# A change to a kernel

A Trainium2 kernel in raw Bass. Each change is traced through the code before it is run; then its result is given, and at the end why.

## The inputs

From the reference program:

~~~python
D_MODEL = 1024
BATCH = 1
SEQ = 512
DEPTH = 2
GRID_W = 64
CTX_LEN = 256
HEAD_DIM = 64
GLA_HEADS = 4
NA_HEADS = 6
SWA_HEADS = 6
SWA_KV_HEADS = 2
GLA_W = GLA_HEADS * HEAD_DIM
NA_W = NA_HEADS * HEAD_DIM
SWA_W = SWA_HEADS * HEAD_DIM
SWA_KV_W = SWA_KV_HEADS * HEAD_DIM
MIX_WIDTH = GLA_W + NA_W + SWA_W
GLA_RANK = 16
GLA_TAU = 16.0
GLA_CHUNK = 64
NA_KH = 8
NA_KW = 16
NA_QW = 16
NA_CB = NA_KW + NA_QW
SWA_WINDOW = 128
SWA_BLOCK = 128
ROPE_THETA = 10000.0
NORM_EPS = 1e-6
D_FF = -(-8 * D_MODEL // (3 * 256)) * 256
IN_SPLITS = (GLA_W, GLA_W, GLA_W, GLA_W, GLA_RANK, GLA_RANK, NA_W, NA_W, NA_W, SWA_W, SWA_KV_W, SWA_KV_W)
IN_WIDTH = sum(IN_SPLITS)
D_MIX = D_MODEL
ATT_HEADS = 8
ATT_HEAD_DIM = 64
ATT_WIDTH = ATT_HEADS * ATT_HEAD_DIM
MLSTM_HEADS = 4
MLSTM_HEAD_DIM = 128
MLSTM_WIDTH = MLSTM_HEADS * MLSTM_HEAD_DIM
Q_RANK = 256
N_IDX_HEADS = 8
IDX_DIM = 64
INDEX_TOPK = 256
Q_BLOCK = 128
MLSTM_CHUNK = 64
CONV_WIDTH = 4
EPS = 1e-6
IN_COLS = sum(IN_SPLITS_2)
def setup_inputs(seed=0):
    out = dict(first_inputs(seed))
    for name, value in second_inputs(seed + 1).items():
        if name != "x":
            out[name + "_2"] = value
    return out
def setup_inputs(seed=0):
    import zlib
    import numpy as np
    out = dict(_drawn_inputs(seed))
    spreads = {}
    factors = {'gla_norm': 3.992,
     'na_rpb': 24.297,
     'swa_sink': 64.0,
     'conv_b_2': 22.198,
     'b_igate_2': 64.0,
     'mlstm_out_norm_2': 4.411,
     'q_latent_norm_2': 5.448,
     'attn_out_norm_2': 5.861,
     'ffn_norm_post_2': 2.776}
    for name, (base, spread) in spreads.items():
        noise = np.random.default_rng([zlib.crc32(name.encode()), seed]).standard_normal(out[name].shape)
        drawn = base * np.exp(spread * noise) if base else spread * noise
        out[name] = jnp.asarray(drawn.astype(out[name].dtype))
    for name, factor in factors.items():
        out[name] = (out[name] * factor).astype(out[name].dtype)
    return out
~~~

## The kernel

This version passes the check below. Parts that the changes do not touch are left out, as marked.

~~~python
from contextlib import ExitStack
import numpy as np
import concourse.bass as bass
from concourse import mybir
F32 = mybir.dt.float32
F32R = mybir.dt.float32r
I32 = mybir.dt.int32
ALU = mybir.AluOpType
ACT = mybir.ActivationFunctionType
AX = mybir.AxisListType.X
PT = 128
D = 1024
KD = D // PT
CTX_T, LAT_T = 2, 4
NT = CTX_T + LAT_T
TOK = NT * PT
FF = 2816
KF = FF // PT
NEG = -1.0e30
TAKEN = -3.0e38
EPS = 1e-6
HD = 64
W1 = 2848
G_Q, G_K, G_V, G_G, G_Z = 0, 256, 512, 768, 1024
N_Q, N_K, N_V = 1056, 1440, 1824
S_Q, S_K, S_V = 2208, 2592, 2720
GLA_H, NA_H, SWA_H = 4, 6, 6
CH = 64
NCH = TOK // CH
W2 = 3408
A_C, A_K, A_V, A_KI, A_WI = 0, 256, 768, 1280, 1344
M_Q, M_K, M_V, M_O, M_I, M_F = 1352, 1864, 2376, 2888, 3400, 3404
ATT_H, ML_H = 8, 4
TOPK = 128
C_ID, C_TRI, C_TRIF, C_ONE, C_SW, C_CAU, C_ROPE, C_FREQ, C_SEL = 0, 128, 640, 768, 896, 1280, 1792, 2048, 2080
C_N = 2080 + 512
SC_N = 14080
H_N = NT * D
P_N = NT * W1
UNIT = 1024
LAND = 4
PARTS = [(0, 8), (8, 15), (15, 22)]
XN = 6144
YB = 8192
ROWN = 15000
# ... lines 46 to 48 left out
ROUND = 12582912.0
# ... lines 50 to 81 left out
    def __init__(self, ps, filled, emptied):
        self.ps, self.filled, self.emptied = ps, filled, emptied
        self.past, self.count = [], {"a": 0, "d": 0}
    def _next(self, by):
        g = len(self.past)
        self.count[by] += 1
        self.past.append((by, self.count[by]))
        return g
    def fill(self, pe, by):
        g = self._next(by)
        if g >= 8:
            who, n = self.past[g - 8]
            pe.wait_ge(self.emptied[who], n)
        return self.ps[g % 8]
    def empty(self, eng, by, mine):
        g = self._next(by)
        if by != mine:
            return None
        eng.wait_ge(self.filled, g + 1)
        return self.ps[g % 8]
    def filled_so_far(self):
        return len(self.past)
    def emptied_by(self, who):
        return self.count[who]
    def share(self, eng):
        g = self._next("d")
        eng.wait_ge(self.filled, g + 1)
        return self.ps[g % 8]
    def all_emptied(self, eng):
        for who in "ad":
            if self.count[who]:
                eng.wait_ge(self.emptied[who], self.count[who])
def layer(nc, T, w, sems, second, with_ctx, nxt, start_loads=()):
    X, P, SC, WR, CN, GB, SM = T["X"], T["P"], T["SC"], T["W"], T["C"], T["G"], T["SM"]
    PS = T["PS"]
    S = sems
    R = 1 if second else 2
    W = W2 if second else W1
    CW = W // 8
    T0 = CTX_T if second else 0
    O0 = 0 if with_ctx else CTX_T
    IN_T, OUT_T = range(T0, NT), range(O0, NT)
    PW = P[:, 0:(NT - T0) * W].rearrange("p (t n) -> p t n", n=W)
    def pr(t, a, n):
        return PW[:, t - T0, a:a + n]
    XV = X.rearrange("p (t n) -> p t n", n=D)
    HH, HL = (T[n].rearrange("p (k n) -> p k n", k=KD) for n in ("h_high", "h_low"))
    GH, GL = (T[n + ("_2" if second else "_1")].rearrange("p (k n) -> p k n", k=8) for n in ("hidden_high", "hidden_low"))
    ROWS = SC[:, 2 * H_N:2 * H_N + 1536]
    TMP = [SC[:, 2 * H_N + 512 * i:2 * H_N + 512 * (i + 1)] for i in range(2)]
    SLM = [P[:, 12288 + 2048 * i:12288 + 2048 * (i + 1)].rearrange("p (k n) -> p k n", k=4) for i in range(2)]
    SC32 = SC[:, 13824:14080].rearrange("p (k m) -> p k m", k=KD)
    BR = P[:, 0:1536]
    PO = P[:, 1536:2048]
    XNV = P[:, XN:XN + NT * D].rearrange("p (t n) -> p t n", n=D)
    GOFF = CTX_T * PT if second else 0
    YBV = P[:, YB:YB + LAT_T * D].rearrange("p (t n) -> p t n", n=D)
    GBV = GB.rearrange("p (s r n) -> p s r n", s=2, r=2)
    ident = CN[:, C_ID:C_ID + 128]
    slots = [WR[:, UNIT * i:UNIT * (i + 1)] for i in range(LAND)]
    WH, WL = ([T[n][:, UNIT * i:UNIT * (i + 1)] for i in range(2)] for n in ("weights_high", "weights_low"))
    SG = [P[:, 14336 + 512 * i:14336 + 512 * (i + 1)] for i in range(2)]
    FT = P[:, 15872:16384]
    VR, VT = SM[:, 0:128], SM[:, 128:256]
    MT = SM[:, 272:272 + 32 * R].rearrange("p (s k r) -> p s k r", s=4, r=R)
    AT = SM[:, 336:336 + 16 * R].rearrange("p (s k r) -> p s k r", s=2, r=R)
    ssq, rstd = SM[:, 368:416], SM[:, 416:464]
    nm, rs, rr, fl = SM[:, 464:468], SM[:, 468:472], SM[:, 472:476], SM[:, 476:480]
    DEC = SM[:, 480:528].rearrange("p (d f c) -> p d f c", d=2, f=2)
    SINK = SM[:, 528:534]
    RPR = SM[0:90, 540:571]
    RPT = SM[0:32, 0:128]
    m8 = SM[:, 666:674]
    GIB, GFB = SM[:, 674:678], SM[:, 678:682]
    IG, LF, BC, T16 = (SM[:, 684 + 16 * i:700 + 16 * i].rearrange("p (t h) -> p t h", h=4) for i in range(4))
    WI = SM[:, 748:780].rearrange("p (t h) -> p t h", h=8)
    PF = SM[:, 780:784]
    ones_col = CN[:, C_ONE:C_ONE + 1]
    small = SM[:, 784:912]
    PI32 = T["PI"]
    V_NEXT = 66 if second else 32
# ... lines 163 to 168 left out
    def unit(src, k, n, split=True):
        if split:
            split_of.append(len(weight_units))
        slot = slots[len(weight_units) % LAND]
        dst = slot[0:src.shape[0], 0:n] if k == 1 else slot[:, 0:k * n].rearrange("p (k n) -> p k n", n=n)
        weight_units.append((dst, src, (k, n), split))
    def cols(wt, a, n, k0, k1, split=True):
        unit(wt[:, a:a + n].rearrange("(k p) n -> p k n", p=PT)[:, k0:k1], k1 - k0, n, split)
# ... lines 177 to 188 left out
    for m0, m1 in PARTS:
# ... lines 190 to 193 left out
        for half in range(2):
# ... lines 195 to 199 left out
    def mod_source(w_mod, i):
        return w_mod[512 * (i % 2):512 * (i % 2 + 1), 512 * (i // 2):512 * (i // 2 + 1)].rearrange("(k p) n -> p k n", p=PT)
    def banks():
        return Banks(PS, S["filled"], {"a": S["emptied_act"], "d": S["emptied_dve"]})
    units = []
    if not second:
        QN = SC[:, 0:2304].rearrange("p (f n) -> p f n", n=TOK)
        KN = SC[:, 2304:4608].rearrange("p (f n) -> p f n", n=TOK)
        NB = SC[:, 4608:9984].rearrange("p (h j c) -> p h j c", h=NA_H, j=14)
        SB = [SC[:, 9984 + 776 * i:9984 + 776 * (i + 1)] for i in range(2)]
        PB = [SC[:, 11536 + 768 * i:11536 + 768 * (i + 1)] for i in range(2)]
        RQ = SC[:, 4608:4608 + 1536].rearrange("p (t n) -> p t n", n=384)
        RK = SC[:, 6144:6144 + 1536].rearrange("p (t n) -> p t n", n=256)
        RT = [SC[:, 7680 + 768 * i:7680 + 768 * (i + 1)] for i in range(2)]
        KS = KN[:, 0:2]
        QS = QN
# ... lines 216 to 239 left out
    else:
        QQ = SC[:, 0:4096].rearrange("p (t n) -> p t n", n=1024)
        RT = [SC[:, 4096 + 1024 * i:4096 + 1024 * (i + 1)] for i in range(2)]
        CQ = SC[:, 4096:5120].rearrange("p (k n) -> p k n", k=2)
        KID = SC[:, 6144:6656].rearrange("p (t n) -> p t n", n=128)
        QTT = SC[:, 6656:8704].rearrange("p (f n) -> p f n", n=512)
        QIT = SC[:, 8704:10752].rearrange("p (f n) -> p f n", n=512)
        KTT = SC[:, 10752:12800].rearrange("p (f n) -> p f n", n=512)
        KIT = SC[:, 12800:13312]
        SCO, WK = SC[:, 0:512], SC[:, 512:1024]
        RL = [SC[:, 1024 + 512 * i:1536 + 512 * i] for i in range(2)]
        MK = SC[:, 2048:3328]
        MKO = [0, 128, 384, 768]
        SB = [SC[:, 3328 + 520 * i:3328 + 520 * (i + 1)] for i in range(3)]
        PB = [SC[:, 4888 + 512 * i:4888 + 512 * (i + 1)] for i in range(2)]
        CSN = SC[:, 13312:13568].rearrange("p (t c f) -> p t c f", t=4, c=2)
        ANG = [SC[:, 13568 + 128 * i:13696 + 128 * i] for i in range(3)]
# ... lines 257 to 266 left out
        QK = SC[:, 0:4096].rearrange("p (f n) -> p f n", n=512)
        CP = [SC[:, 4096 + 516 * i:4096 + 516 * (i + 1)] for i in range(2)]
        CT = SC[0:4, 5200:5712]
# ... lines 270 to 284 left out
    if not second:
        QI = SC[:, 0:3072].rearrange("p (d f n) -> p d f n", d=2, f=2)
        KI = SC[:, 3072:6144].rearrange("p (d f n) -> p d f n", d=2, f=2)
        LA = SC[:, 6144:9216].rearrange("p (t n) -> p t n", n=512)
        KE = SC[:, 9216:12288].rearrange("p (t d n) -> p t d n", d=2, n=256)
        SE = SC[:, 9216:12288].rearrange("p (d c f e) -> p d c f e", d=2, c=NCH, f=2)
        EB = [SC[:, 12288 + 768 * i:13056 + 768 * i] for i in range(2)]
        ZT = SC[0:33, 12288:13056]
        WZ = SC[0:33, 13056:13568]
        GN = SC[:, 13824:14080]
        AM = [SC[:, 6144 + 1024 * i:7168 + 1024 * i].rearrange("p (d h n) -> p d h n", d=2, h=4) for i in range(2)]
        MN = SC[:, 9216:12288]
        order = [list(range(NCH)), [3, 2, 1, 0] + list(range(NCH - 1, 3, -1))]
        first = [order[0][0], order[1][0]]
    YF = [A_K, A_K + 128, A_K + 256, A_K + 384, M_Q, M_Q + 128, M_Q + 256, M_Q + 384] if second else \
         [G_Q, G_Q + 128, N_Q, N_Q + 128, N_Q + 256, S_Q, S_Q + 128, S_Q + 256]
    def spans(tt):
        out = []
        if tt[0] < CTX_T:
            out.append((0, CTX_T * PT, R - 1))
        return out + [(CTX_T * PT, LAT_T * PT, 0)]
# ... lines 306 to 311 left out
        def quarter(v):
            n = v.shape[-1] // 512
            return v.rearrange("a (c q n) -> a q c n", q=4, n=PT)[:, q].broadcast_to([32, n, PT])
# ... lines 315 to 336 left out
    with nc.Block() as block:
        @block.tensor
        def _(pe):
            B = banks()
            mine = dict(part=0)
            def next_unit():
                j = len(release)
                _, _, (k, n), split = weight_units[j]
                if not split:
                    pe.wait_ge(S["landed%d" % (j % LAND)], 16 * (j // LAND + 1))
                    return slots[j % LAND][:, 0:k * n].rearrange("p (k n) -> p k n", n=n)
                s_ = n_of[j]
                pe.wait_ge(S["w_low"], s_ + 1)
                return [v[s_ % 2][:, 0:k * n].rearrange("p (k n) -> p k n", n=n) for v in (WH, WL)]
            def used():
                release.append(("filled", B.filled_so_far()))
            def part_used(mm):
                mm.then_inc(S["unit_part"], 1)
                mine["part"] += 1
                release.append(("unit_part", mine["part"]))
            def product(ah, al, tt, off, n, k0, k1, by, ready=None):
                out_banks = {}
                for k in range(k0, k1, 2):
                    kn = min(k + 2, k1)
                    wh, wl = next_unit()
                    if ready:
                        pe.wait_ge(S["emptied_dve"], ready[kn - 1])
                    for i, t in enumerate(tt):
                        if k == k0:
# ... lines 366 to 373 left out
                    if kn == k1:
                        used()
                    else:
                        part_used(mm)
            def turn_norm(which):
                tt = OUT_T if which else IN_T
                pe.wait_ge(S["normed%d" % which], len(tt))
                for f in range(KD):
                    for a, cnt, r in spans(tt):
                        bank = B.fill(pe, "d")
                        for i in range(cnt // PT):
                            mm = pe.transpose(bank[:, i * PT:(i + 1) * PT], XNV[:, a // PT + i, f * PT:(f + 1) * PT], ident)
                        mm.then_inc(S["filled"], 1)
            def turn_columns(src, by, tt=None):
                for a, cnt, r in spans(tt or IN_T):
                    bank = B.fill(pe, by[0])
                    by.append(by.pop(0))
                    for i in range(cnt // PT):
                        mm = pe.transpose(bank[:, i * PT:(i + 1) * PT], src(a // PT + i), ident)
                    mm.then_inc(S["filled"], 1)
# ... lines 394 to 398 left out
            def mod_tile(i, wt):
                bank = B.fill(pe, "d")
                for k in range(4):
                    for q in range(4):
                        mm = pe.matmul(bank[32 * q:32 * q + 32, 0:PT], SC32[:, 4 * (i % 2) + k, :], wt[:, k, q * PT:(q + 1) * PT],
                                       start=(k == 0), stop=(k == 3))
                mm.then_inc(S["filled"], 1)
# ... lines 406 to 446 left out
                def turned(i):
                    u = us[i]
                    nb = len(u["v"])
                    pe.wait_ge(S[name + prob], i + 1)
                    if i >= 1:
                        pe.wait_ge(S[name + "_turned_dve"], i)
                        if n_act(us, i):
                            pe.wait_ge(S[name + "_turned_act"], n_act(us, i))
                    src = (SM2 if mlstm else SB)[i % ns]
                    for j in range(nb):
                        mm = pe.transpose(PS[4 + j // 4][:, (j % 4) * PT:(j % 4 + 1) * PT], src[:, j * PT:(j + 1) * PT], ident)
                    mm.then_inc(S[name + "_turn"], 1)
                def values(i):
                    u = us[i]
                    pe.wait_ge(S[name + "_turned_dve"], i + 1)
                    if n_act(us, i + 1):
                        pe.wait_ge(S[name + "_turned_act"], n_act(us, i + 1))
                    if i >= 2:
                        pe.wait_ge(S[name + "_out"], i - 1)
                    pb = (PB2 if mlstm else PB)[i % 2]
                    for j, (t, c) in enumerate(u["v"]):
                        mm = pe.matmul(PS[6 + i % 2][:, 0:128], pb[:, j * PT:(j + 1) * PT], pr(t, c - u.get("off", 0), 128),
                                       start=(j == 0), stop=(j == len(u["v"]) - 1))
                    mm.then_inc(S[name + "_values"], 1)
# ... lines 471 to 629 left out
            def mod_beside(i):
                if i == 0:
                    pe.wait_ge(S["silu_next"], 1)
                pe.wait_ge(S["mod_landed"], 16 * (i + 1))
                mod_tile(i, SLM[0])
                mod_release.append(B.filled_so_far())
# ... lines 636 to 657 left out
        def _(sp):
            for dst, src in start_loads:
                sp.dma_start(dst, src).then_inc(S["start"], 16)
            for dst, src in small_loads:
                sp.dma_start(dst, src).then_inc(S["small"], 16)
            if start_loads:
                for i in range(24):
                    if i >= 2:
                        sp.wait_ge(S["filled"], first_mod_release[i - 2])
                    sp.dma_start(SLM[i % 2], mod_source(w["w_mod"], i)).then_inc(S["mod_first%d" % (i % 2)], 16)
            for j, (dst, src, _, _) in enumerate(weight_units):
                if j == LAND and z_loads:
                    sp.wait_ge(S["zeroed"], 1)
                    for d_, s_ in z_loads:
                        sp.dma_start(d_, s_).then_inc(S["z_loaded"], 16)
                if j >= LAND:
                    if weight_units[j - LAND][3]:
                        sp.wait_ge(S["w_low"], n_of[j - LAND] + 1)
                    else:
                        name, n = release[j - LAND]
                        sp.wait_ge(S[name], n)
                sp.dma_start(dst, src).then_inc(S["landed%d" % (j % LAND)], 16)
                if nxt and j in beside:
                    i = beside[j]
                    if i == 0:
                        sp.wait_ge(S["mod_room"], 1)
                    else:
                        sp.wait_ge(S["filled"], mod_release[i - 1])
                    sp.dma_start(SLM[0], mod_source(nxt["w_mod"], i)).then_inc(S["mod_landed"], 16)
        @block.gpsimd
        def _(pool):
            if not second:
                pool.wait_ge(S["h_ready"], 1)
                pool.memset(WZ, 0.0).then_inc(S["zeroed"], 1)
                pool.wait_ge(S["zeroed"], 1)
                pool.memset(ZT[32:33, :], 1.0).then_inc(S["z_ones"], 1)
        @block.scalar
        def _(act):
            B = banks()
            steps = [0]
            def step(ins):
                steps[0] += 1
                ins.then_inc(S["act_step"], 1)
                act.wait_ge(S["act_step"], steps[0])
            def copy_out(bank, dst):
                act.activation(dst, bank, ACT.Copy).then_inc(S["emptied_act"], 1)
            nroot = [0]
            nsplit = [0]
            def split():
                s_ = nsplit[0]
                nsplit[0] += 1
                j = split_of[s_]
                _, _, (k, n), _ = weight_units[j]
                act.wait_ge(S["landed%d" % (j % LAND)], 16 * (j // LAND + 1))
                if s_ >= 2:
                    act.wait_ge(S[release[split_of[s_ - 2]][0]], release[split_of[s_ - 2]][1])
                act.activation(WH[s_ % 2][:, 0:k * n], slots[j % LAND][:, 0:k * n], ACT.Copy).then_inc(S["w_high"], 1)
            def modulate(which, tt):
                for f in range(KD):
                    for a, cnt, r in spans(tt):
                        bank = B.share(act)
                        act.activation(HH[:, f, a:a + cnt], bank[:, 0:cnt], ACT.Identity, scale=AT[:, which, f, r:r + 1],
                                       bias=MT[:, 2 * which, f, r:r + 1]).then_inc(S["h_high"], 1)
            def roots(n):
                nroot[0] += 1
                act.wait_ge(S["mean_sq"], nroot[0])
                act.activation(ssq[:, 0:n], ssq[:, 0:n], ACT.Sqrt).then_inc(S["root"], 1)
            def columns(dst, by, tt=None):
                for a, cnt, r in spans(tt or IN_T):
                    bank = B.empty(act, by, "a")
                    if bank is not None:
                        copy_out(bank[:, 0:cnt], dst(a, cnt))
            def attention(name, us, scale, mlstm=False):
                sb, pb = (SB2, PB2) if mlstm else (SB, PB)
                ns = depth(us, mlstm)
                for i in range(len(us) + ns - 1):
                    if i < len(us):
# ... lines 735 to 749 left out
                        else:
                            m = u["n"] + (u["sink"] is not None)
                            act.activation(sb[i % ns][:, 0:m], sb[i % ns][:, 0:m], ACT.Exp, bias=nm[:, c:c + 1],
                                           accum_out=rs[:, c:c + 1]).then_inc(S[name + "_exp"], 1)
                    if i >= ns - 1:
                        k = i - ns + 1
                        nb = len(us[k]["v"])
                        if nb > 4:
                            act.wait_ge(S[name + "_turn"], k + 1)
                            if k >= 2:
                                act.wait_ge(S[name + "_values"], k - 1)
                            act.activation(pb[k % 2][:, 512:128 * nb], PS[5][:, 0:128 * (nb - 4)], ACT.Copy).then_inc(S[name + "_turned_act"], 1)
            def silu_rows(at, event):
                out = SC32.rearrange("p k (m r) -> p k m r", r=len(at))
                for r, v in enumerate(at):
                    ins = act.activation(out[:, :, :, r], VT[:, v:v + 8].unsqueeze(2).broadcast_to([PT, KD, 32 // len(at)]), ACT.Silu)
                ins.then_inc(S[event], 1)
            act.wait_ge(S["vectors"], 1)
            B.empty(act, "d", "a")
            if start_loads:
                silu_rows([V_C, V_CC], "silu_c")
                for _ in range(24):
                    B.empty(act, "d", "a")
            for _ in range(2):
                B.empty(act, "d", "a")
            for s_ in range(2):
                for half in range(2):
                    for r in range(R):
                        bank = B.empty(act, "a", "a")
                        copy_out(bank[:, :], GBV[:, s_, r, half * 512:(half + 1) * 512])
            roots(len(IN_T))
            split()
            modulate(0, IN_T)
            for j in range(8):
                for i in range(4 if j < 7 else 3):
                    split()
                for i, t in enumerate(IN_T):
                    bank = B.empty(act, turn[i % 2], "a")
                    if bank is not None:
                        copy_out(bank[:, 0:CW], pr(t, CW * j, CW))
            if not second:
# ... lines 791 to 804 left out
                for d in (1, 0):
                    for f in range(2):
                        for i, (a, cnt, r) in enumerate(spans(IN_T)):
# ... lines 808 to 810 left out
                            act.activation(EB[0][:, a:a + cnt], bank[:, 0:cnt], ACT.Exp)
                            act.activation(EB[1][:, a:a + cnt], bank[:, 0:cnt], ACT.Exp, scale=-1.0).then_inc(S["emptied_act"], 1)
                        k += 1
                for t in IN_T:
# ... lines 815 to 882 left out
            for f in range(KD):
                for a, cnt, r in spans(OUT_T):
                    bank = B.share(act)
                    act.activation(HH[:, f, a:a + cnt], bank[:, 0:cnt], ACT.Copy).then_inc(S["h_high"], 1)
            for j in range(2):
                for i in range(4 if j == 0 else 3):
                    split()
                for _ in OUT_T:
                    B.empty(act, "d", "a")
            if second:
                roots(LAT_T)
            roots(len(OUT_T))
            split()
            modulate(1, OUT_T)
            if nxt:
                act.wait_ge(S["mod_room"], 1)
                silu_rows([V_NEXT + 8 * i for i in range(n_next)], "silu_next")
            def ahead():
                if nsplit[0] < len(split_of):
                    split()
            q, read = 0, []
            for m0, m1 in PARTS:
                for m in range(m0, m1):
                    ahead()
                    for a, cnt, r in spans(OUT_T):
                        bank = B.empty(act, "a", "a")
                        if q >= 2:
                            act.wait_ge(S["emptied_dve"], read[q - 2])
                        act.activation(SG[q % 2][:, 0:cnt], bank[:, 0:cnt], ACT.Silu).then_inc(S["emptied_act"], 1)
                        q += 1
# ... lines 913 to 915 left out
                        read.append(B.emptied_by("d"))
                    if nxt:
                        B.empty(act, "d", "a")
                for half in range(2):
                    for k in range(m0, m1, 2):
                        ahead()
                    for _ in OUT_T:
                        B.empty(act, "d", "a")
                    if nxt and m1 == KF:
                        B.empty(act, "d", "a")
            if second:
                roots(LAT_T)
        @block.vector
        def _(dve):
            B = banks()
            steps = [0]
            def step(ins):
                steps[0] += 1
                ins.then_inc(S["dve_step"], 1)
                dve.wait_ge(S["dve_step"], steps[0])
            def copy_out(bank, dst):
                dve.tensor_copy(dst, bank).then_inc(S["emptied_dve"], 1)
            nroot = [0]
            def inverse_root(n, width, dst=None):
                dve.tensor_scalar(ssq[:, 0:n], ssq[:, 0:n], 1.0 / width, EPS, ALU.mult, ALU.add).then_inc(S["mean_sq"], 1)
                nroot[0] += 1
                dve.wait_ge(S["root"], nroot[0])
                step(dve.reciprocal(rstd[:, 0:n], ssq[:, 0:n]))
            def square_sums(src, junk, cols_):
                for i in range(len(src)):
                    ins = dve.tensor_tensor_reduce(junk[i], src[i], src[i], 1.0, 0.0, ALU.mult, ALU.add, ssq[:, i:i + 1])
                step(ins)
            def norm(which, tt):
                square_sums([XV[:, t, :] for t in tt], [XNV[:, t, :] for t in tt], None)
                inverse_root(len(tt), D)
                for i, t in enumerate(tt):
                    dve.tensor_scalar(XNV[:, t, :], XV[:, t, :], rstd[:, i:i + 1], None, ALU.mult).then_inc(S["normed%d" % which], 1)
            nsplit, nhigh = [0], [0]
            def split():
                s_ = nsplit[0]
                nsplit[0] += 1
                _, _, (k, n), _ = weight_units[split_of[s_]]
                dve.wait_ge(S["w_high"], s_ + 1)
                dve.tensor_tensor(WL[s_ % 2][:, 0:k * n], slots[split_of[s_] % LAND][:, 0:k * n],
                                  WH[s_ % 2][:, 0:k * n].bitcast(F32), ALU.subtract).then_inc(S["w_low"], 1)
            def after_high():
                bank = B.share(dve)
                nhigh[0] += 1
                dve.wait_ge(S["h_high"], nhigh[0])
                return bank
            def low(f, a, cnt, src):
                dve.tensor_tensor(HL[:, f, a:a + cnt], src, HH[:, f, a:a + cnt].bitcast(F32), ALU.subtract).then_inc(S["emptied_dve"], 1)
            def modulate(which, tt):
                n = 0
                for f in range(KD):
                    for a, cnt, r in spans(tt):
                        bank, tmp = after_high(), TMP[n % 2]
                        if n >= 2:
                            dve.wait_ge(S["emptied_dve"], B.emptied_by("d") - 2)
                        n += 1
                        step(dve.tensor_scalar(tmp[:, 0:cnt], bank[:, 0:cnt], AT[:, which, f, r:r + 1],
                                               MT[:, 2 * which, f, r:r + 1], ALU.mult, ALU.add))
                        low(f, a, cnt, tmp[:, 0:cnt])
            def columns(dst, by, tt=None):
                for a, cnt, r in spans(tt or IN_T):
                    bank = B.empty(dve, by, "d")
                    if bank is not None:
                        copy_out(bank[:, 0:cnt], dst(a, cnt))
# ... lines 984 to 997 left out
            def rotate(x, dst, H, cos, sin, tmp):
                c = cos.unsqueeze(2).broadcast_to([PT, 4, H, 32])
                s_ = sin.unsqueeze(2).broadcast_to([PT, 4, H, 32])
                x1, x2, d1, d2 = x[:, :, :, 0:32], x[:, :, :, 32:64], dst[:, :, :, 0:32], dst[:, :, :, 32:64]
                t1, t2 = (z[:, 0:4 * H * 32].rearrange("p (t h f) -> p t h f", t=4, h=H) for z in tmp)
                dve.tensor_tensor(t1, x1, s_, ALU.mult)
                step(dve.tensor_tensor(t2, x2, s_, ALU.mult))
                dve.tensor_tensor(d1, x1, c, ALU.mult)
                step(dve.tensor_tensor(d2, x2, c, ALU.mult))
                dve.tensor_tensor(d1, d1, t2, ALU.subtract)
                return dve.tensor_tensor(d2, d2, t1, ALU.add)
            def attention(name, us, scale, mlstm=False):
# ... lines 1010 to 1012 left out
                def weigh(i):
# ... lines 1014 to 1016 left out
                    if mlstm:
# ... lines 1018 to 1024 left out
                        dve.scalar_tensor_tensor(SM2[i % 2][:, 0:nk], b[:, 0:nk], float(np.float32(128 ** -0.5)), s_[:, 0:nk],
                                                 ALU.mult, ALU.mult, accum_out=rs[:, c:c + 1]).then_inc(S[name + "_prob"], 1)
                        return
                    if i >= ns:
# ... lines 1029 to 1037 left out
                def turned(i):
                    nb = min(len(us[i]["v"]), 4)
                    dve.wait_ge(S[name + "_turn"], i + 1)
                    if i >= 2:
                        dve.wait_ge(S[name + "_values"], i - 1)
                    dve.tensor_copy(pb[i % 2][:, 0:128 * nb], PS[4][:, 0:128 * nb]).then_inc(S[name + "_turned_dve"], 1)
                def output(i):
                    u, c = us[i], i % 4
                    dve.wait_ge(S[name + "_exp"], i + 1)
                    if mlstm:
                        dve.wait_ge(S[name + "_prob"], i + 1)
                        step(dve.scalar_tensor_tensor(rr[:, c:c + 1], rs[:, c:c + 1], -1.0, rs[:, c:c + 1], ALU.mult, ALU.max))
                        step(dve.tensor_tensor(rr[:, c:c + 1], rr[:, c:c + 1], fl[:, c:c + 1], ALU.max))
                        step(dve.reciprocal(rr[:, c:c + 1], rr[:, c:c + 1]))
                    else:
                        step(dve.reciprocal(rr[:, c:c + 1], rs[:, c:c + 1]))
                    dve.wait_ge(S[name + "_values"], i + 1)
                    dv, off = u["y"].shape[-1], u.get("off", 0)
                    dve.tensor_scalar(u["y"], PS[6 + i % 2][:, off:off + dv], rr[:, c:c + 1], None, ALU.mult).then_inc(S[name + "_out"], 1)
                for i in range(len(us) + ns):
                    if i < len(us):
                        weigh(i)
                    if 0 <= i - ns + 1 < len(us):
                        turned(i - ns + 1)
                    if 0 <= i - ns < len(us):
                        output(i - ns)
                dve.wait_ge(S[name + "_out"], len(us))
            dve.wait_ge(S["small"], n_small)
            if start_loads:
                dve.wait_ge(S["start"], 16 * len(start_loads))
            bank = B.empty(dve, "d", "d")
            dve.tensor_copy(VT[:, 0:nvec], bank[:, 0:nvec]).then_inc(S["emptied_dve"], 1)
            dve.wait_ge(S["emptied_dve"], 1)
            dve.sem_inc(S["vectors"], 1)
            mod_first = [0]
            def mod_tile(i):
                bank = B.empty(dve, "d", "d")
                rows = ROWS[:, (i // 2) * PT:(i // 2 + 1) * PT]
                if i % 2 == 0:
                    copy_out(bank[:, 0:PT], rows)
                    mod_first[0] = B.emptied_by("d")
                else:
                    dve.wait_ge(S["emptied_dve"], mod_first[0])
                    dve.tensor_tensor(rows, rows, bank[:, 0:PT], ALU.add).then_inc(S["emptied_dve"], 1)
            if start_loads:
                for i in range(24):
                    mod_tile(i)
                dve.wait_ge(S["emptied_dve"], B.emptied_by("d"))
            if second:
                step(dve.tensor_tensor(ROWS, ROWS, BR, ALU.add))
# ... lines 1088 to 1091 left out
            else:
                dve.tensor_tensor(ROWS, ROWS, BR, ALU.add).then_inc(S["mod_rows"], 1)
            for i in range(2):
                bank = B.empty(dve, "d", "d")
                dve.tensor_copy(MT[:, 2 * i:2 * i + 2].rearrange("p s k r -> p (s k) r"),
                                bank.rearrange("p (k m) -> p k m", m=32)[:, :, 0:R]).then_inc(S["emptied_dve"], 1)
            dve.wait_ge(S["emptied_dve"], B.emptied_by("d"))
            for s_, v in ((0, V_N1), (1, V_N2)):
                for r in range(R):
                    ins = dve.scalar_tensor_tensor(AT[:, s_, :, r], MT[:, 2 * s_ + 1, :, r], 1.0, VT[:, v:v + 8], ALU.add, ALU.mult)
            step(ins)
            for _ in range(4 * R):
                B.empty(dve, "a", "d")
            norm(0, IN_T)
            split()
            modulate(0, IN_T)
            dve.wait_ge(S["emptied_dve"], B.emptied_by("d"))
            dve.sem_inc(S["h_ready"], 1)
            for j in range(8):
                for i in range(4 if j < 7 else 3):
# ... lines 1112 to 1116 left out
            if not second:
# ... lines 1118 to 1128 left out
                for f in range(2):
                    columns(lambda a, cnt: QI[:, 0, f, a:a + cnt], "d")
                    columns(lambda a, cnt: KI[:, 0, f, a:a + cnt], "d")
                dve.wait_ge(S["emptied_dve"], B.emptied_by("d"))
                dve.wait_ge(S["ln_z"], 1)
                dve.tensor_tensor(la, MN, la, ALU.subtract).then_inc(S["log_decay"], 1)
                for d in (1, 0):
                    for f in range(2):
                        for _ in spans(IN_T):
                            B.empty(dve, "a", "d")
                        dve.wait_ge(S["emptied_act"], B.emptied_by("a"))
                        edge = EB[0].rearrange("p (c s) -> p c s", s=CH)[:, :, CH - 1 if d == 0 else 0]
                        dve.tensor_copy(DEC[:, d, f, :], edge)
                        dve.scalar_tensor_tensor(QI[:, d, f, :], EB[0], HD ** -0.5, QI[:, 0, f, :], ALU.mult, ALU.mult)
                        dve.tensor_tensor(KI[:, d, f, :], EB[1], KI[:, 0, f, :], ALU.mult).then_inc(S["decay_used"], 1)
                for _ in IN_T:
                    B.empty(dve, "a", "d")
                dve.wait_ge(S["emptied_act"], B.emptied_by("a"))
                for d in range(2):
                    ins = dve.tensor_tensor(KE[:, :, d, :], KE[:, :, d, :], PW[:, :, G_K:G_K + 256], ALU.mult)
# ... lines 1149 to 1217 left out
            else:
# ... lines 1219 to 1242 left out
                    dve.tensor_scalar(CQ[:, k, :], bank[:, :], VT[:, V_QL + k:V_QL + k + 1], None, ALU.mult).then_inc(S["emptied_dve"], 1)
# ... lines 1244 to 1270 left out
                for n in range(1, LAT_T):
                    nk = 128 * (n + 1)
                    for h in range(8):
# ... lines 1274 to 1277 left out
                        else:
                            dve.scalar_tensor_tensor(SCO[:, 0:nk], RL[g % 2][:, 0:nk], WI[:, n, h:h + 1], SCO[:, 0:nk],
                                                     ALU.mult, ALU.add).then_inc(S["index_sum"], 1)
                        g += 1
                        dve.wait_ge(S["index_sum"], g)
# ... lines 1283 to 1301 left out
                for f in range(8):
                    B.empty(dve, "a", "d")
                    dve.wait_ge(S["emptied_act"], B.emptied_by("a"))
                    x = CP[f % 2]
                    step(dve.tensor_scalar(QK[:, f, :], x[:, 0:512], cw[:, 0, f:f + 1], VT[:, V_CB + f:V_CB + f + 1], ALU.mult, ALU.add))
                    for j in (1, 2):
                        step(dve.scalar_tensor_tensor(QK[:, f, :], x[:, j:j + 512], cw[:, j, f:f + 1], QK[:, f, :], ALU.mult, ALU.add))
                    dve.scalar_tensor_tensor(QK[:, f, :], x[:, 3:515], cw[:, 3, f:f + 1], QK[:, f, :], ALU.mult, ALU.add).then_inc(S["conv"], 1)
                dve.wait_ge(S["ln_f"], 1)
                dve.tensor_tensor(LF, LF, T16, ALU.subtract).then_inc(S["log_forget"], 1)
                bank = B.empty(dve, "d", "d")
                dve.tensor_copy(BC.rearrange("p t h -> p (t h)"), bank[:, 0:16]).then_inc(S["emptied_dve"], 1)
                dve.wait_ge(S["emptied_dve"], B.emptied_by("d"))
                dve.tensor_tensor(T16, IG, BC, ALU.subtract).then_inc(S["gate_cols"], 1)
                bank = B.empty(dve, "d", "d")
# ... lines 1317 to 1321 left out
            for f in range(KD):
                for a, cnt, r in spans(OUT_T):
                    low(f, a, cnt, after_high()[:, 0:cnt])
            def add_gated(which, bank, t, half):
                r = 1 if t < CTX_T else 0
                a = 512 * half
                dve.tensor_tensor(FT, bank[:, :], GBV[:, which, r, a:a + 512], ALU.mult).then_inc(S["emptied_dve"], 1)
                dve.wait_ge(S["emptied_dve"], B.emptied_by("d"))
                step(dve.tensor_tensor(XV[:, t, a:a + 512], XV[:, t, a:a + 512], FT, ALU.add))
            def add_normed(which):
                dve.wait_ge(S["emptied_dve"], B.emptied_by("d"))
                square_sums([YBV[:, t, :] for t in range(LAT_T)], [P[:, D * t:D * (t + 1)] for t in range(LAT_T)], None)
                inverse_root(LAT_T, D)
                for t in range(LAT_T):
                    ins = dve.scalar_tensor_tensor(YBV[:, t, :], YBV[:, t, :], rstd[:, t:t + 1], GBV[:, which, 0, :], ALU.mult, ALU.mult)
                step(ins)
                for t in range(LAT_T):
                    ins = dve.tensor_tensor(XV[:, CTX_T + t, :], XV[:, CTX_T + t, :], YBV[:, t, :], ALU.add)
                step(ins)
            def outputs(which, half, more=False):
                if more:
                    dve.wait_ge(S["emptied_dve"], B.emptied_by("d"))
                for t in OUT_T:
                    bank = B.empty(dve, "d", "d")
                    if not second:
                        add_gated(which, bank, t, half)
                        continue
                    y = YBV[:, t - CTX_T, 512 * half:512 * (half + 1)]
                    if more:
                        dve.tensor_tensor(y, y, bank[:, :], ALU.add).then_inc(S["emptied_dve"], 1)
                    else:
                        copy_out(bank[:, :], y)
# ... lines 1354 to 1363 left out
            def ahead():
                if nsplit[0] < len(split_of):
                    split()
            q = 0
            for m0, m1 in PARTS:
                for m in range(m0, m1):
# ... lines 1370 to 1374 left out
                    for a, cnt, r in spans(OUT_T):
                        dve.wait_ge(S["emptied_dve"], B.emptied_by("d"))
                        bank = B.empty(dve, "d", "d")
                        gated += 1
# ... lines 1379 to 1381 left out
                        step(dve.tensor_tensor(GH[:, m - m0, at], SG[q % 2][:, 0:cnt], bank[:, 0:cnt], ALU.mult))
                        dve.tensor_tensor(GL[:, m - m0, at], FT[:, 0:cnt], GH[:, m - m0, at].bitcast(F32), ALU.subtract).then_inc(S["emptied_dve"], 1)
                        q += 1
                    if nxt:
# ... lines 1386 to 1394 left out
def depth(us, mlstm):
    return 2 if mlstm or any(u["na"] for u in us) else 3
def n_act(us, i):
    return sum(len(u["v"]) > 4 for u in us[:i])
def nb_part(NB, g, half):
    return NB[64 * half:64 * half + 64, :, :, 4 * g:4 * g + 4].rearrange("p h j c -> p c h j")
def bank_part(bank, half):
    a = 1 - half
    return bank[64 * half:64 * half + 64, :].rearrange("p (c n) -> p c n", c=4)[:, :, 0:90].rearrange("p c (h r) -> p c h r", h=NA_H)[:, :, :, a:a + 14]
FIRST = ["x", "c", "ctx", "c_ctx", "w_mod", "b_mod", "norm_mix", "norm_ffn", "w_in", "gla_wa2_f", "gla_ba_f",
         "gla_wa2_b", "gla_ba_b", "gla_norm", "na_rpb", "swa_sink", "w_out", "w_gate", "w_up", "w_down", "final_norm"]
SECOND = ["c", "positions", "w_mod", "b_mod", "mix_norm_pre", "mix_norm_post", "w_in", "q_latent_norm", "w_q_up",
          "w_qidx_up", "conv_w", "conv_b", "b_igate", "b_fgate", "attn_out_norm", "mlstm_out_norm", "w_out",
          "ffn_norm_pre", "ffn_norm_post", "w_gate_up", "w_down"]
class Semaphores(dict):
    def __init__(self, nc, stack):
        super().__init__()
        self.nc, self.stack = nc, stack
    def __missing__(self, name):
        self[name] = self.stack.enter_context(self.nc.semaphore(name))
        return self[name]
    def all(self):
        nums = sorted(s.num for s in self.values())
        assert nums == list(range(nums[0], nums[-1] + 1))
        return range(nums[0], nums[-1] + 1)
def program(nc, a, out):
    with ExitStack() as stack:
        def sb(name, n, dt=F32):
            return stack.enter_context(nc.sbuf_tensor(name, [PT, n], dt))[:, :]
        at = {}
        T = dict(X=sb("x_res", NT * D))
# ... lines 1426 to 1428 left out
        T.update(W=sb("weights", LAND * UNIT), weights_high=sb("weights_high", 2 * UNIT, F32R),
                 weights_low=sb("weights_low", 2 * UNIT, F32R), C=sb("constants", C_N), G=sb("gates", 4 * D),
                 SM=sb("small", 928), PI=sb("positions_sb", 4, I32))
# ... lines 1432 to 1435 left out
        T["PS"] = [stack.enter_context(nc.psum_tensor("bank%d" % i, [PT, 512], F32))[:, :] for i in range(8)]
        S = Semaphores(nc, stack)
        X, P = T["X"], T["P"]
        XV = X.rearrange("p (t n) -> p t n", n=D)
        def end_of_layer():
            nc.all_engine_barrier(sems_to_clear=S.all())
# ... lines 1442 to 1445 left out
            def row(name):
                return a[name][l:l + 1]
# ... lines 1448 to 1458 left out
        ssq, rstd = T["SM"][:, 368:372], T["SM"][:, 416:420]
# ... lines 1460 to 1462 left out
            def _(sp):
                sp.dma_start(gain, a["final_norm"].rearrange("(a n) -> a n", a=1).broadcast_to([PT, D])).then_inc(S["small"], 16)
            @block.vector
            def _(dve):
                for t in range(LAT_T):
                    x = XV[:, CTX_T + t, :]
                    ins = dve.tensor_tensor_reduce(P[:, D * (t + 1):D * (t + 2)], x, x, 1.0, 0.0, ALU.mult, ALU.add, ssq[:, t:t + 1])
                ins.then_inc(S["dve_step"], 1)
                dve.wait_ge(S["dve_step"], 1)
                dve.tensor_scalar(ssq, ssq, 1.0 / D, EPS, ALU.mult, ALU.add).then_inc(S["mean_sq"], 1)
                dve.wait_ge(S["root"], 1)
                dve.reciprocal(rstd, ssq).then_inc(S["dve_step"], 1)
                dve.wait_ge(S["dve_step"], 2)
                dve.wait_ge(S["small"], 16)
                for t in range(LAT_T):
                    x = XV[:, CTX_T + t, :]
                    dve.scalar_tensor_tensor(x, x, rstd[:, t:t + 1], gain, ALU.mult, ALU.mult)
            @block.scalar
            def _(act):
                act.wait_ge(S["mean_sq"], 1)
                act.activation(ssq, ssq, ACT.Sqrt).then_inc(S["root"], 1)
# ... lines 1484 to 1486 left out
            def row(name):
                return b[name][l:l + 1]
            def mat(name):
                return b[name][l]
# ... lines 1491 to 1501 left out
            def _(sp):
                sp.dma_start(out.rearrange("a (t p) n -> p (a t) n", p=PT), XV[:, CTX_T:]).then_inc(S["stored"], 16)
                sp.wait_ge(S["stored"], 16)
def kernel(**inputs):
# ... lines 1506 to 1512 left out
    for name, v in {**given, "constants": constants, "onehot": onehot}.items():
        v = np.ascontiguousarray(v)
        arrays["in_" + name] = v
        args[name] = nc.dram_tensor("in_" + name, v.shape, mybir.dt.from_np(v.dtype), kind="ExternalInput").ap()
    out = nc.dram_tensor("out", (1, LAT_T * PT, D), F32, kind="ExternalOutput").ap()
# ... lines 1518 to 1521 left out
~~~

## The check

Each version is built for the chip and then run in the instruction-level simulator with its race detector on. The run must end, and the outputs must be finite and agree with the reference within bounds. A version can fail by a data race, a semaphore race, a deadlock, NaN or inf, wrong values, a read of memory that it has not written, or a refusal by the build. The simulator fills memory that was never written with NaN and refuses most reads of bytes that still belong to an earlier tile.

## Change 1, to the kernel above

~~~diff
--- before.py
+++ after.py
@@ -377,7 +377,8 @@
                         part_used(mm)
             def turn_norm(which):
                 tt = OUT_T if which else IN_T
-                pe.wait_ge(S["normed%d" % which], len(tt))
+                pe.wait_ge(S["normed%d" % which], (len(tt) + 1) // 2)
+                pe.wait_ge(S["normed_act%d" % which], len(tt) // 2)
                 for f in range(KD):
                     for a, cnt, r in spans(tt):
                         bank = B.fill(pe, "d")
@@ -722,6 +723,25 @@
                 nroot[0] += 1
                 act.wait_ge(S["mean_sq"], nroot[0])
                 act.activation(ssq[:, 0:n], ssq[:, 0:n], ACT.Sqrt).then_inc(S["root"], 1)
+            def norm(which, tt):
+                for i, t in enumerate(tt):
+                    if which:
+                        act.wait_ge(S["x_done"], i + 1)
+                    if which or i % 2:
+                        ins = act.activation(XNV[:, t, :], XV[:, t, :], ACT.Square, accum_out=ssq[:, i:i + 1])
+                ins.then_inc(S["squared"], 1)
+                roots(len(tt))
+                act.wait_ge(S["inverse%d" % which], 1)
+                for i, t in enumerate(tt):
+                    if i % 2:
+                        act.activation(XNV[:, t, :], XV[:, t, :], ACT.Copy, scale=rstd[:, i:i + 1]).then_inc(S["normed_act%d" % which], 1)
+            def output_squares(junk):
+                for t in range(LAT_T):
+                    B.empty(act, "d", "a")
+                    act.wait_ge(S["emptied_dve"], B.emptied_by("d"))
+                    ins = act.activation(junk[:, D * t:D * (t + 1)], YBV[:, t, :], ACT.Square, accum_out=ssq[:, t:t + 1])
+                ins.then_inc(S["squared"], 1)
+                roots(LAT_T)
             def columns(dst, by, tt=None):
                 for a, cnt, r in spans(tt or IN_T):
                     bank = B.empty(act, by, "a")
@@ -764,6 +784,8 @@
                 for r, v in enumerate(at):
                     ins = act.activation(out[:, :, :, r], VT[:, v:v + 8].unsqueeze(2).broadcast_to([PT, KD, 32 // len(at)]), ACT.Silu)
                 ins.then_inc(S[event], 1)
+            if not start_loads:
+                norm(0, IN_T)
             act.wait_ge(S["vectors"], 1)
             B.empty(act, "d", "a")
             if start_loads:
@@ -777,7 +799,8 @@
                     for r in range(R):
                         bank = B.empty(act, "a", "a")
                         copy_out(bank[:, :], GBV[:, s_, r, half * 512:(half + 1) * 512])
-            roots(len(IN_T))
+            if start_loads:
+                norm(0, IN_T)
             split()
             modulate(0, IN_T)
             for j in range(8):
@@ -887,12 +910,13 @@
             for j in range(2):
                 for i in range(4 if j == 0 else 3):
                     split()
+                if second and j:
+                    output_squares(P[:, 0:LAT_T * D])
+                    continue
                 for _ in OUT_T:
                     B.empty(act, "d", "a")
-            if second:
-                roots(LAT_T)
-            roots(len(OUT_T))
             split()
+            norm(1, OUT_T)
             modulate(1, OUT_T)
             if nxt:
                 act.wait_ge(S["mod_room"], 1)
@@ -919,12 +943,13 @@
                 for half in range(2):
                     for k in range(m0, m1, 2):
                         ahead()
-                    for _ in OUT_T:
-                        B.empty(act, "d", "a")
+                    if second and half and m1 == KF:
+                        output_squares(SC[:, 0:LAT_T * D])
+                    else:
+                        for _ in OUT_T:
+                            B.empty(act, "d", "a")
                     if nxt and m1 == KF:
                         B.empty(act, "d", "a")
-            if second:
-                roots(LAT_T)
         @block.vector
         def _(dve):
             B = banks()
@@ -941,14 +966,21 @@
                 nroot[0] += 1
                 dve.wait_ge(S["root"], nroot[0])
                 step(dve.reciprocal(rstd[:, 0:n], ssq[:, 0:n]))
-            def square_sums(src, junk, cols_):
-                for i in range(len(src)):
-                    ins = dve.tensor_tensor_reduce(junk[i], src[i], src[i], 1.0, 0.0, ALU.mult, ALU.add, ssq[:, i:i + 1])
-                step(ins)
+            nsquared = [0]
+            def squared():
+                nsquared[0] += 1
+                dve.wait_ge(S["squared"], nsquared[0])
             def norm(which, tt):
-                square_sums([XV[:, t, :] for t in tt], [XNV[:, t, :] for t in tt], None)
+                if which:
+                    dve.wait_ge(S["x_done"], len(tt))
+                else:
+                    for i, t in list(enumerate(tt))[::2]:
+                        ins = dve.tensor_tensor_reduce(XNV[:, t, :], XV[:, t, :], XV[:, t, :], 1.0, 0.0, ALU.mult, ALU.add, ssq[:, i:i + 1])
+                    step(ins)
+                squared()
                 inverse_root(len(tt), D)
-                for i, t in enumerate(tt):
+                dve.sem_inc(S["inverse%d" % which], 1)
+                for i, t in list(enumerate(tt))[::2]:
                     dve.tensor_scalar(XNV[:, t, :], XV[:, t, :], rstd[:, i:i + 1], None, ALU.mult).then_inc(S["normed%d" % which], 1)
             nsplit, nhigh = [0], [0]
             def split():
@@ -1062,6 +1094,8 @@
                     if 0 <= i - ns < len(us):
                         output(i - ns)
                 dve.wait_ge(S[name + "_out"], len(us))
+            if not start_loads:
+                norm(0, IN_T)
             dve.wait_ge(S["small"], n_small)
             if start_loads:
                 dve.wait_ge(S["start"], 16 * len(start_loads))
@@ -1102,7 +1136,8 @@
             step(ins)
             for _ in range(4 * R):
                 B.empty(dve, "a", "d")
-            norm(0, IN_T)
+            if start_loads:
+                norm(0, IN_T)
             split()
             modulate(0, IN_T)
             dve.wait_ge(S["emptied_dve"], B.emptied_by("d"))
@@ -1328,16 +1363,15 @@
                 dve.tensor_tensor(FT, bank[:, :], GBV[:, which, r, a:a + 512], ALU.mult).then_inc(S["emptied_dve"], 1)
                 dve.wait_ge(S["emptied_dve"], B.emptied_by("d"))
                 step(dve.tensor_tensor(XV[:, t, a:a + 512], XV[:, t, a:a + 512], FT, ALU.add))
+                if which == 0 and half == 1:
+                    dve.sem_inc(S["x_done"], 1)
             def add_normed(which):
                 dve.wait_ge(S["emptied_dve"], B.emptied_by("d"))
-                square_sums([YBV[:, t, :] for t in range(LAT_T)], [P[:, D * t:D * (t + 1)] for t in range(LAT_T)], None)
+                squared()
                 inverse_root(LAT_T, D)
                 for t in range(LAT_T):
-                    ins = dve.scalar_tensor_tensor(YBV[:, t, :], YBV[:, t, :], rstd[:, t:t + 1], GBV[:, which, 0, :], ALU.mult, ALU.mult)
-                step(ins)
-                for t in range(LAT_T):
-                    ins = dve.tensor_tensor(XV[:, CTX_T + t, :], XV[:, CTX_T + t, :], YBV[:, t, :], ALU.add)
-                step(ins)
+                    step(dve.scalar_tensor_tensor(YBV[:, t, :], YBV[:, t, :], rstd[:, t:t + 1], GBV[:, which, 0, :], ALU.mult, ALU.mult))
+                    dve.tensor_tensor(XV[:, CTX_T + t, :], XV[:, CTX_T + t, :], YBV[:, t, :], ALU.add).then_inc(S["x_done" if which == 0 else "x_final"], 1)
             def outputs(which, half, more=False):
                 if more:
                     dve.wait_ge(S["emptied_dve"], B.emptied_by("d"))
~~~

### Trace

1. The diff, hunk by hunk.
- PE `turn_norm`: one wait on `normed` becomes waits on `normed` and the new `normed_act`.
- ACT: new `norm` and `output_squares`, touching XNV, YBV, `ssq`, `rstd`, `squared`, `x_done`, `inverse0/1`.
- ACT prologue: `norm(0)` comes first when `start_loads` is empty, else replaces `roots(len(IN_T))`.
- ACT output projection: `output_squares(P[:, 0:4096])` on j=1 of a second layer, then `split()`, `norm(1)`.
- ACT feed-forward: `output_squares(SC[:, 0:4096])` on the last half; the trailing `roots` goes.
- DVE: `square_sums` removed, `squared` added, `norm` rewritten and moved early without `start_loads`.
- DVE `add_gated` and `add_normed`: increments of `x_done` and `x_final`.

2. Counts in `turn_norm`. For 6 tiles the waits are `normed` 3 and `normed_act` 3; DVE takes i=0,2,4 and ACT 1,3,5. For 4 tiles they are 2 and 2. Both sides increment once per tile, so every tile is covered.

3. `norm(0)` handshake. DVE reduces even tiles into `ssq` columns 0,2,4 and steps; ACT squares 1,3,5 and the last increments `squared`. ACT is strict FIFO by the Trainium skill's TensorE page, and its completion increment sits on the last Square itself. DVE waits `squared`≥1, issues the mean (`mean_sq`), ACT takes the root (`root`), DVE runs `step(dve.reciprocal(...))` and only then `dve.sem_inc(S["inverse0"])`. ACT waits for that before reading `rstd`. The Square junk and the final scaled write share XNV[t], but `squared`, `mean_sq` and `inverse` lie between them. The chain is complete.

4. Early placement. Does `norm(0)` at the head of a later layer read or overwrite something live? X was finished in the previous block, and a barrier ends the layer. XNV is P[6144:12288]; BR is 0:1536, and PO is 1536:2048. The small loads are left out. Both engines put the call first, so neither waits behind a bank. In the first layer ACT reads X without waiting on `start`; it has waited `vectors`, which DVE raises after waiting for `start`. That closes the load.

5. `x_done` in a first layer. `add_gated` adds, steps, and on half 1 does `sem_inc`. ACT waits i+1 before `Square` of tile i, and half 0 is already in. For t=0 the value is 1, for the last of 6 it is 6. The junk goes to XNV while DVE uses FT at 15872 and PE still multiplies from HH and HL, so the bytes are disjoint. Earlier PE reads of the projections in P precede the filled banks that DVE has emptied.

6. Second layer: XNV tile t starts at 6144+1024t, YBV tile t-2 at 8192+1024(t-2), which is the same address. Could ACT's junk overwrite YBV before its use? `add_normed` does `step(scalar_tensor_tensor)` on YBV[t], then the add into X, whose completion increments `x_done`. ACT's Square of tile i waits i+1, so the add has already read exactly those bytes. YBV[i+1] lies 1024 floats further on. DVE itself waits `x_done`≥4 and `squared` before it writes XNV. The overlap is ordered.

7. `output_squares` in the projection. ACT runs `B.empty(act, "d", "a")`, then waits `emptied_dve` at its own count, which mirrors DVE's count as the existing `read` list does. On j=1, tile t has its second half emptied, and all first halves came earlier. Junk P[0:4096] does not meet YBV at 8192. The `ssq` columns were last read by earlier reciprocals, each stepped before later DVE increments that ACT has now waited for. Four empties are counted, the same as the removed loop, and `continue` skips only that loop.

8. `output_squares` in the feed-forward. The last part has m0=15, m1=22, half 1; the tile's y is complete after this bank. Junk is SC[0:4096]. Does anybody read it? `2 * H_N` as the offset of ROWS suggests HH and HL occupy the start of SC, but the address lines are left out. If so, the last reads of HH are the gate and up products of m=21, before the filled banks in question; the down product reads GH and GL. ROWS at 12288 and SC32 at 13824 are outside. Placing the junk in P would have been the hazard, if the hidden halves live there; the layout lines that settle it are left out.

9. Order of roots. The DVE sequence of `squared` in a second layer is norm(0), add_normed(0), norm(1), add_normed(1): values 1 to 4. ACT raises it in the same order, and each `roots` follows its own Squares. Head norms call `roots` without `squared`, so they do not shift it. ACT now takes `split()` after the first roots and before `norm(1)`. That split needs only a landed unit and a PE release from the projection, whose banks DVE empties before `add_normed`; no cycle forms. In the feed-forward ACT blocks in roots before counting the `nxt` bank, but `B.empty` for a DVE bank waits for nothing, and that DVE tile needs PE alone.

10. `rstd` reuse: DVE rewrites it after ACT's scaled copies. Those copies raise `normed_act`, PE waits for it, and DVE then waits for filled banks, which orders the rewrite.

11. End of a second layer. `x_final` is raised but nobody waits for it, and the old last `step(ins)` is gone. Can the next block read X too soon, or the clear precede the increment? The final norm in `program` already writes X with no increment, and the next block reads it. The block boundary must therefore drain DVE, which covers this add and its increment before `all_engine_barrier` clears.

12. Operand legality. `ACT.Square` with `accum_out` has the shape of the existing Exp with `accum_out`, whose reuse of columns shows it overwrites. `ACT.Copy` with `scale=rstd[:, i:i + 1]` takes a per-partition pointer; the ScalarE page allows pointer scale for an ACTIVATE, and bias is left at its default. Whether left-out lines still call `square_sums` cannot be seen; its printed callers are all replaced. Seven more semaphores come through `Semaphores`, numbered in sequence.

13. Weighing: no printed fault remains. The riskiest access is ACT's junk write into XNV over YBV, closed by `x_done` on each add. Second is the SC[0:4096] junk, resting on a layout partly left out. The forecast is that the version passes, with residual doubt about the layout and the unwaited `x_final`.

Verdict before the run: it passes the check (chance of passing: 83 in 100).

### Result

The version failed with a data race.

~~~text
RaceCondition: Single-core race (core 0)
READ(small) without proper synchronization with prior op WRITE(small) which is DVE instruction #1031, but this READ is only synchronized with DVE instructions through #1029.
Prior Instruction I-18279 : DVE TensorScalarPtr out=[dt.float32@small_set+337:[[928, 128], [2, 8]]] in=[dt.float32@small_set+289:[[928, 128], [2, 8]], 1, dt.float32@small_set+144:[[928, 128], [1, 8]]] op0=AluOpType.add reverse0=False op1=AluOpType.mult reverse1=False apply_transpose=False is_tensor_scalar_addr=False is_scalar_tensor_tensor=True is_tensor_tensor_scan=False negate_second_output=False 
Current Instruction I-17289 : ACT Activation wait:S[filled]>=12 out=[dt.float32r@h_high_49_set:[[6144, 128], [1, 256]]] in=[dt.float32@bank3_set:[[512, 128], [1, 256]], dt.float32@small_set+273:[[928, 128], [1, 1]], dt.float32@small_set+337:[[928, 128], [1, 1]], 0] func=ActivationFunctionType.Identity  update:S[h_high]++1
~~~

## Trying a fix

The READ is ACT's modulate(0) Activation: f=0, context span, scale at small+337 (`AT[:, 0, 0, 1:2]`), behind `filled`>=12. The prior WRITE, DVE #1031, is the `scalar_tensor_tensor` filling `AT[:, 0, :, 1]`; ACT is ordered only through #1029. Formerly ACT's `roots(len(IN_T))` waited for `mean_sq`, raised after the AT writes and `step(ins)`. Change 1's `if not start_loads:` calls move both `norm(0, IN_T)` ahead of those writes, so in later layers neither `mean_sq` nor `inverse0` covers AT. Bank 12 proves only that PE transposed XNV, also normed before AT. `dve_step` orders DVE alone. A repair can signal ACT after `step(ins)` and be waited for before `modulate(0, IN_T)`. This keeps the early norm. It serves both layer kinds; `modulate(1, OUT_T)` follows the same wait.

~~~diff
--- before.py
+++ after.py
@@ -803,4 +803,5 @@
                 norm(0, IN_T)
             split()
+            act.wait_ge(S["scales"], 1)
             modulate(0, IN_T)
             for j in range(8):
@@ -1135,4 +1136,5 @@
                     ins = dve.scalar_tensor_tensor(AT[:, s_, :, r], MT[:, 2 * s_ + 1, :, r], 1.0, VT[:, v:v + 8], ALU.add, ALU.mult)
             step(ins)
+            dve.sem_inc(S["scales"], 1)
             for _ in range(4 * R):
                 B.empty(dve, "a", "d")
~~~

`step(ins)` waits for the last of the AT writes before DVE raises `scales`, and ACT waits for it before its first AT or MT operand. DVE reaches the increment without needing ACT's modulate, so no cycle forms, and one increment meets one wait per layer before the clear. One more semaphore is used. The remaining risk is a second fault further on, since second layers with `output_squares` and the unwaited `x_final` may not have run yet. A pass is the likelier outcome. Chance of passing: 82 in 100.

The patched version passed the check.

The run confirms that the new `scales` edge closes the reported race and that no second fault shows, `x_final` included; the patched version was not run on a chip. It cures the fault and keeps the early `norm(0, IN_T)`. With `start_loads`, `inverse0` already covers AT, so the wait adds nothing there. It could also stand before `split()`. "Bank 12" is the twelfth fill, in bank3, and also orders the MT copies.

## Why change 1 failed

The deciding rule, from the Trainium skill's architecture page, is that engines order only through semaphores. Before the change a second edge also protected ACT's read of AT: PE's wait for `normed0`, which DVE raised after the AT writes and now raises before them in later layers.

What remains in the reported layer, where `R` is 2, is the count of fills: 0 to 2 are emptied by DVE, 3 to 10 by ACT, and PE's refills of banks 0 to 2 wait for `emptied_dve` up to 3, which reaches the second MT copy and no further. A chip can therefore read an old scale; not run.

The trace in hindsight. Step 4 went wrong. It tested the early call for live X and P bytes and said "Both engines put the call first, so neither waits behind a bank". It did not ask what else the old place of `norm(0)` protected.

No step visited `modulate(0, IN_T)`, two lines below the removed `roots(len(IN_T))`, or asked who writes AT before it. Listing what ACT's `mean_sq` wait had covered would have shown `step(ins)` of the AT writes. Counting 1+2+8 fills would have shown that the twelfth reaches DVE only up to the MT copies. Step 13 falls with step 4: its "no printed fault remains" is false, since the lost edge can be read from the printed lines.

Step 11 leaned partly on the final norm's unsynchronised write in the existing code. The unwaited `x_final` also stands in the patched version, which passed, so the check raised no objection to it; the chip is not settled by that.

To carry over. When a handshake between two engines is moved earlier, list every write by the signalling engine that the old wait covered, and check that each later reader still has a semaphore behind that write.
